# A change to a kernel

A Trainium2 kernel in raw Bass. Each change is traced through the code before it is run; then its result is given, and at the end why.

## The inputs

From the reference program:

~~~python
D_MODEL = 1024
BATCH = 1
SEQ = 256
DEPTH = 2
N_MIXERS = 2
N_A = (DEPTH + 1) // 2
N_B = DEPTH // 2
EPS = 1e-6
M_HEADS = 8
M_DV = D_MODEL // M_HEADS
M_DK = M_DV // 2
M_CHUNK = 128
GATE_CAP = 15.0
A_IN = 2 * M_HEADS * M_DK + 2 * D_MODEL + 2 * M_HEADS
G_CHUNK = 128
G_FFN = 4 * D_MODEL
G_HALF = G_FFN // 2
G_GROUP = 128
G_GROUPS = G_HALF // G_GROUP
FFN_HIDDEN = 4 * D_MODEL
DEPTH_2 = 1
CHUNK = 64
Q_BLOCK = 128
ATT_HEADS = 8
ATT_HEAD_DIM = 64
ATT_WIDTH = ATT_HEADS * ATT_HEAD_DIM
IDX_HEADS = 8
IDX_DIM = 64
TOPK_MAX = 256
REL_BUCKETS = 32
REL_MAX_DIST = 1024
CONV_CH = 512
CONV_WIDTH = 31
N_BRANCH = 2
PEER_HEADS = 8
N_KEYS = 128
N_EXPERTS = N_KEYS * N_KEYS
PEER_QDIM = 256
PEER_HALF = PEER_QDIM // 2
PEER_TOPK = 16
PEER_TOKEN_BLOCK = 128
PLE_DIM = 256
IN_WIDTHS = (ATT_WIDTH, ATT_WIDTH, ATT_WIDTH, IDX_HEADS * IDX_DIM, IDX_DIM, IDX_HEADS, 2 * CONV_CH, N_BRANCH * D_MODEL)
_drawn_inputs = setup_inputs
def setup_inputs(seed=0):
    out = dict(first_inputs(seed))
    for name, value in second_inputs(seed + 1).items():
        if name != "x":
            out[name + "_2"] = value
    return out
def setup_inputs(seed=0):
    import zlib
    import numpy as np
    out = dict(_drawn_inputs(seed))
    spreads = {}
    factors = {'b_b_in': 3.69,
     'b_ln_b': 4.771,
     'rel_bias_2': 3.916,
     'b_gate_2': 7.805,
     'q_norm_g_2': 6.201,
     'k_norm_g_2': 6.072,
     'conv_b_2': 3.092,
     'conv_ln_b_2': 4.4,
     'ple_norm_g_2': 7.224}
    for name, (base, spread) in spreads.items():
        noise = np.random.default_rng([zlib.crc32(name.encode()), seed]).standard_normal(out[name].shape)
        drawn = base * np.exp(spread * noise) if base else spread * noise
        out[name] = __import__('jax').numpy.asarray(drawn.astype(out[name].dtype))
    for name, factor in factors.items():
        out[name] = (out[name] * factor).astype(out[name].dtype)
    return out
~~~

## The kernel

This version passes the check below. Parts that the changes do not touch are left out, as marked.

~~~python
from contextlib import ExitStack
import concourse.bass as bass
from concourse import mybir
ALU = mybir.AluOpType
ACT = mybir.ActivationFunctionType
F32 = mybir.dt.float32
F32R = mybir.dt.float32r
U32 = mybir.dt.uint32
AX_X = mybir.AxisListType.X
P = 128
TOK = 256
TT = TOK // P
D = 1024
DC = D // P
# ... lines 15 to 19 left out
AH = 64
# ... lines 21 to 24 left out
PK = 16
NSEL = H * PK
NKEYS = 128
# ... lines 28 to 34 left out
GBUF = 16
HEADS = 2
SLICE = HEADS * PK
SLICES = H // HEADS
STEPS = TT * SLICES
DIAGS = 8
UNITS = [("ada0a", 4), ("ada0b", 2), ("a_qk", 2), ("a_v", 2), ("a_o", 2), ("ada0c", 2), ("ada0d", 2),
         ("ada0e", 2), ("ada1a", 2), ("a_out", 2), ("ada1b", 2), ("up0", 8), ("down0", 8), ("ada1c", 2), ("b_u", 4),
# ... lines 43 to 55 stand in the diff
def starts(table):
    out, at = {}, 0
    for name, n in table:
        out[name] = at
        at += n
    out["end"] = at
    return out
UNIT0, BLOCK0, TURN0, SPARE0 = starts(UNITS), starts(BLOCKS), starts(TURNS), starts(SPARES)
SPLIT0 = starts([(name, 2 * n * (name in SPLIT)) for name, n in UNITS])
FIRST = ("a_qk", "up0", "b_u", "up1", "qi")
# ... lines 66 to 84 stand in the diff
    g = PLACE[row]
    return ("row_summed", SUMMED[g]) if by_pe(row) else ("row_read", READ[g])
def bcast(ap, axis, n):
    v = ap.unsqueeze(axis)
    shape = list(v.shape)
    shape[axis] = n
    return v.to_broadcast(shape)
def build(nc, A, out):
    with ExitStack() as ctx:
        sems = {}
        def sem(name):
            if name not in sems:
                sems[name] = ctx.enter_context(nc.semaphore(name))
            return sems[name]
        def sb(name, shape, dt=F32):
            return ctx.enter_context(nc.sbuf_tensor(name, shape, dt))
        ring = sb("ring", [P, RING, HALF])
        modf = sb("mod", [P, 10 * D])
        xs = sb("xs", [P, TT, D])
        hT = sb("hT", [P, DC, TOK])
        ybuf = sb("ybuf", [P, TT, D])
        arena = sb("arena", [P, 12808])
# ... lines 107 to 110 left out
        ncols = sb("ncols", [P, 7, DC])
# ... lines 112 to 116 left out
        late = sb("late", [P, 12 * D])
        ident = consts[:, 0:P]
# ... lines 119 to 123 left out
        def carve(buf, start, dims):
            n = 1
            for d in dims:
                n *= d
            v = buf[:, start:start + n]
            if len(dims) == 2:
                v = v.rearrange("p (a b) -> p a b", a=dims[0])
            elif len(dims) == 3:
                v = v.rearrange("p (a b c) -> p a b c", a=dims[0], b=dims[1])
            elif len(dims) == 4:
                v = v.rearrange("p (a b c d) -> p a b c d", a=dims[0], b=dims[1], c=dims[2])
            return v
# ... lines 136 to 146 left out
        ss, std, rstd = tiny(TT), tiny(TT), tiny(TT)
# ... lines 148 to 198 left out
        fgrow = carve(modf, 4096, (D,))
# ... lines 200 to 216 left out
        ycT = carve(modf, 9216, (4, TOK))
        yct = carve(arena, 1024, (TT, CH))
        ysg = carve(arena, 3072, (TT, CH))
        clng = carve(arena, 12152, (CH,))
        clnb = carve(arena, 6400, (CH,))
        cT = carve(arena, 5376, (4, TOK))
        pqT = carve(arena, 0, (HC, TOK))
# ... lines 224 to 231 stand in the diff
        sig = carve(arena, 6144, (TT, D))
        wproj = carve(late, 10240, (2, D))
        sv = carve(modf, 6144, (H, 2, PK))
        sif = carve(modf, 6400, (H, 2, PK))
        topv = carve(modf, 6656, (H, PK))
        tjf = carve(modf, 6784, (2, H, PK))
        i12 = carve(modf, 7040, (2, H, PK))
        gateT = carve(modf, 7296, (TT, NSEL))
        dots = carve(modf, 7552, (TT, NSEL))
        actv = carve(modf, 7808, (TT, NSEL))
        siu = carve(modf, 8704, (H, 2, PK)).bitcast(U32)
        tju = carve(modf, 8960, (3, H, PK)).bitcast(U32)
        eidx = carve(modf, 9344, (TT, NSEL)).bitcast(U32)
        gmax, gsum, grec = tiny(H), tiny(H), tiny(H)
        rel_dram = nc.dram_tensor("rel_rows", (H, RELS), F32, kind="Internal").ap()
        G = ctx.enter_context(nc.psum_tensor("G", [P, 2, 2, 512], F32))
        T = ctx.enter_context(nc.psum_tensor("T", [P, 2, 512], F32))
        M = ctx.enter_context(nc.psum_tensor("M", [P, 2, 512], F32))
# ... lines 250 to 254 left out
        g_free = [sem("g_free0"), sem("g_free1")]
        t_ready = sem("t_ready")
        t_free = [sem("t_free0"), sem("t_free1")]
        m_ready, m_free = sem("m_ready"), sem("m_free")
        block = ctx.enter_context(nc.Block())
        def block_done(eng, name, i):
            what, count = signal(name, i)
            eng.wait_ge(sem(what), count)
            return BLOCK0[name] + i
        def read_out(eng, name, i):
            b = BLOCK0[name] + i
            eng.wait_ge(g_free[b % 2], b // 2 + 1)
# ... lines 267 to 274 left out
        def _(sp):
            sp.dma_start(ccol, A["c"]).then_inc(sem("l_c"), 16)
            for h in range(RING):
                sp.dma_start(ring[:, h, :], A["wpack"][h]).then_inc(raw_full[h], 16)
                if h == 2:
                    sp.dma_start(xs[:, :, :], A["x"].rearrange("(t p) d -> p t d", p=P)).then_inc(sem("x_loaded"), 16)
            with sp.Fori(1, 2 * UNIT0["end"] // RING) as i:
                for j in range(RING):
                    sp.wait_ge(raw_free[j], i)
                    sp.dma_start(ring[:, j, :], A["wpack"][RING * i + j]).then_inc(raw_full[j], 16)
            for t in range(TT):
                for nb in range(2):
                    n = slice(nb * 512, (nb + 1) * 512)
                    sp.wait_ge(sem("out_done"), 2 * t + nb + 1)
                    sp.dma_start(out[t * P:(t + 1) * P, n], xs[:, t, n]).then_inc(sem("stored"), 16)
            sp.wait_ge(sem("stored"), 64)
        @block.gpsimd
        def _(pool):
            def load(dst, src, name):
                pool.dma_start(dst, src).then_inc(sem(name), 16)
# ... lines 295 to 311 left out
            pool.wait_ge(m_free, SPARE0["rel"] + 1)
            pool.dma_start(rel_dram, relwork[0:H, :]).then_inc(sem("rel_out"), 16)
            pool.wait_ge(sem("rel_out"), 16)
            pool.wait_ge(m_free, SPARE0["pv1"] + 1)
            for k in range(2):
                load(gain0[:, k, :], A["norm_g"][0, 2 * k + 1].partition_broadcast(P), "l_gain")
            pool.wait_ge(sem("x_ready"), 2)
# ... lines 319 to 322 left out
            for n in (TURN0["norm2"] + 2, TURN0["norm2"] + 3):
                pool.wait_ge(t_free[n % 2], n // 2 + 1)
# ... lines 325 to 329 left out
            pool.wait_ge(sem("x_ready"), 4)
# ... lines 331 to 333 left out
            for n in (TURN0["norm4"] + 2, TURN0["norm4"] + 3):
                pool.wait_ge(t_free[n % 2], n // 2 + 1)
            load(bgrow[0:1, :], A["b_gate"].unsqueeze(0), "l_bgate")
            pool.wait_ge(sem("dots_done"), 3)
            load(clnb, A["conv_ln_b"].partition_broadcast(P), "l_cln")
            pool.wait_ge(m_free, SPARE0["att"])
            load(fgrow, A["ffn_norm_g"].partition_broadcast(P), "l_fg")
            for i in range(2):
                read_out(pool, "out", i)
            load(skT, A["skT"], "l_sk")
            load(ptT, A["pT"], "l_pt")
            load(wproj, A["w_ple_proj"], "l_proj")
            for g, row in enumerate(GATHERS):
# ... lines 347 to 360 stand in the diff
        def _(act):
            n_act = [0]
            def link(ins):
                n_act[0] += 1
                ins.then_inc(sem("act_step"), 1)
                act.wait_ge(sem("act_step"), n_act[0])
            made = [0]
            def split_high(q, raw, i=0):
                act.wait_ge(raw_full[raw % RING], 16 * i + 16 * (raw // RING + 1))
                if q >= 2:
                    act.wait_ge(split_used, 4 * i + (q - 1))
                nc.scalar.activation(whi[:, q % 2, :], ring[:, raw % RING, :], ACT.Copy).then_inc(hi_done, 1)
# ... lines 373 to 380 left out
            def x_high(name):
                for g in range(4):
                    n = TURN0[name] + g
                    act.wait_ge(t_free[n % 2], n // 2 + 1)
                    nc.scalar.activation(hTh[:, 2 * g:2 * g + 2, :], hT[:, 2 * g:2 * g + 2, :],
                                         ACT.Copy).then_inc(sem("x_high"), 1)
            def norm(n):
# ... lines 388 to 393 left out
                else:
                    split_one(FIRST[n], 0, 0)
                    act.wait_ge(sem("x_ready"), n)
                for t in range(TT):
                    link(nc.scalar.activation(ybuf[:, t, :], xs[:, t, :], ACT.Square, accum_out=ss[:, t:t + 1]))
                nc.scalar.activation(std, ss, ACT.Sqrt, bias=epsc, scale=1.0 / D).then_inc(sem("norm_std"), 1)
# ... lines 400 to 402 left out
                for t in range(TT):
                    nc.scalar.activation(ybuf[:, t, :], xs[:, t, :], ACT.Copy,
                                         scale=rstd[:, t:t + 1]).then_inc(sem("norm_xhat"), 1)
# ... lines 406 to 410 left out
            def post(name):
                if name == "b_out":
                    act.wait_ge(sem("gains"), 4)
                for nb in range(2):
                    b = block_done(act, name, nb)
                    nc.scalar.activation(ybuf[:, :, nb * 512:(nb + 1) * 512], G[:, b % 2, :, :],
                                         ACT.Copy).then_inc(g_free[b % 2], 1)
# ... lines 418 to 502 left out
            nc.scalar.activation(qiT, Gc(b % 2), ACT.Copy).then_inc(g_free[b % 2], 1)
            rel0 = rel8.rearrange("p a (b s) -> p (a b) s", s=P)
            def rectify(n):
                act.wait_ge(m_ready, SPARE0["dots"] + n + 1)
                if n == 0:
                    nc.scalar.activation(rel0.rearrange("p (b j) s -> p b j s", b=2), MP, ACT.Relu).then_inc(m_free, 1)
                else:
                    act.wait_ge(sem("dots_done"), n)
                    nc.scalar.activation(rel8.rearrange("p (b j) s -> p b j s", b=2),
                                         M[:, :, :].rearrange("p b (j s) -> p b j s", s=TOK),
                                         ACT.Relu).then_inc(m_free, 1)
            split("glu", 1)
            b = block_done(act, "glu", 0)
            nc.scalar.activation(aT, Gc(b % 2), ACT.Copy).then_inc(g_free[b % 2], 1)
# ... lines 517 to 519 left out
            nc.scalar.activation(gsig, Gc(b % 2), ACT.Sigmoid).then_inc(g_free[b % 2], 1)
            rectify(1)
            for n, dst in enumerate((qtok, ktok, vatt)):
                if n < 2:
                    split("qkv", n + 1)
                else:
                    for a in range(2):
                        act.wait_ge(sem("qss"), a + 1)
                        nc.scalar.activation(qroot[:, a, :, :], qss[:, a, :, :], ACT.Sqrt, bias=epsc,
                                             scale=1.0 / AH).then_inc(sem("qroot"), 1)
                    act.wait_ge(sem("glu_done"), 1)
                b = block_done(act, "qkv", n)
                nc.scalar.activation(dst, G[:, b % 2, :, :], ACT.Copy).then_inc(g_free[b % 2], 1)
                if n == 0:
                    rectify(2)
            def gate_sigmoid(nb):
                b = block_done(act, "gates", nb)
                nc.scalar.activation(gates[:, :, nb * 512:(nb + 1) * 512], G[:, b % 2, :, :],
                                     ACT.Sigmoid).then_inc(g_free[b % 2], 1)
            def exponentials(t):
                act.wait_ge(sem("lneg"), t + 1)
                for h in range(H):
                    v = logit[:, h, 0:P * (t + 1)]
                    nc.scalar.activation(v, v, ACT.Exp, bias=lneg[:, t, h:h + 1],
                                         accum_out=lsum[:, t, h:h + 1]).then_inc(sem("probs"), 1)
# ... lines 545 to 552 left out
                nc.scalar.activation(lnstd[:, t:t + 1], mv[:, t, 1:2], ACT.Sqrt, bias=epsc).then_inc(sem("cln_std"), 1)
            act.wait_ge(sem("cln"), 2)
            nc.scalar.activation(ysg, yct, ACT.Sigmoid).then_inc(sem("ysg"), 1)
            for u in range(2):
                split("out", u)
                if u == 0:
                    x_high("mix_c")
# ... lines 560 to 569 stand in the diff
                act.wait_ge(sem("norm_rstd"), 6)
                nc.scalar.activation(psc[t][:, 4 * s:4 * s + 4, :], M8[:, 0:4, :], ACT.Copy,
                                     scale=rstd[:, t:t + 1]).then_inc(m_free, 1)
            def gate_exp(q):
                act.wait_ge(sem("topv"), q + 1)
                v = topv[:, q % SLICES * HEADS:(q % SLICES + 1) * HEADS, :]
                nc.scalar.activation(v, v, ACT.Exp).then_inc(sem("gate_exp"), 1)
            def expert_gelu(q):
                t, s = divmod(q, SLICES)
                act.wait_ge(sem("row_read"), READ[PLACE[0, t, (s + 1) * SLICE - 1]])
                n = slice(s * SLICE, (s + 1) * SLICE)
                nc.scalar.activation(actv[:, t, n], dots[:, t, n], ACT.Gelu_apprx_tanh).then_inc(sem("gelu"), 1)
            def spread(q):
# ... lines 583 to 619 stand in the diff
                pe.wait_ge(raw_full[h % RING], 16 * (h // RING + 1))
                return ring[:, h % RING, :].rearrange("p (k n) -> p k n", k=DC)
            def block_free(b):
                if b >= 2:
                    pe.wait_ge(g_free[b % 2], b // 2)
            def product(dst, lhs, rhs, first=True, last=True):
                for k in range(DC):
                    ins = nc.tensor.matmul(dst, lhs(k), rhs(k), start=(first and k == 0), stop=(last and k == DC - 1))
                return ins
# ... lines 629 to 640 left out
            def split_half(kind, b, half, q):
                wh, wl = [buf[:, q % 2, :].rearrange("p (k n) -> p k n", k=DC) for buf in (whi, wlo)]
                for piece in range(2):
                    if kind is cols:
                        dst = G[:, b % 2, piece, half * 256:(half + 1) * 256]
                        part = slice(piece * P, (piece + 1) * P)
# ... lines 647 to 649 left out
                    else:
                        dst = G[:, b % 2, half, piece * TOK:(piece + 1) * TOK]
                        part = slice(piece * P, (piece + 1) * P)
# ... lines 653 to 658 left out
            def simple(kind, xT, name, n=None, u0=0):
                for i in range(u0, u0 + (n or dict(UNITS)[name])):
                    b = BLOCK0[name] + i
                    block_free(b)
                    for half in range(2):
# ... lines 664 to 667 left out
                        else:
                            kind(b, half, raw(h), xT).then_inc(raw_free[h % RING], 1)
            def x_split(name):
                pe.wait_ge(sem("x_low"), 4 * (X_SPLIT.index(name) + 1))
            def long_sum(b, xT, h0, parts):
                block_free(b)
                for half in range(2):
                    for g in range(parts):
                        h = h0 + half * parts + g
                        cols(b, half, raw(h), xT, DC * g, g == 0, g == parts - 1).then_inc(raw_free[h % RING], 1)
            def turn(name, g, pieces):
                n = TURN0[name] + g
                if n >= 2:
                    pe.wait_ge(t_free[n % 2], n // 2)
                for s, piece in enumerate(pieces):
                    ins = piece(T[:, n % 2, s * P:(s + 1) * P])
                ins.then_inc(t_ready, 1)
            def turned(name, count):
                last = TURN0[name] + count - 1
                for n in (last, last - 1):
                    if n >= 0:
                        pe.wait_ge(t_free[n % 2], n // 2 + 1)
            def flipped(src):
                return lambda dst: nc.tensor.transpose(dst[0:src.shape[1], :], src, ident)
# ... lines 692 to 850 left out
            def gate_product(nb):
                b = BLOCK0["gates"] + nb
                block_free(b)
                for half in range(2):
                    h, c0 = 2 * (UNIT0["gates"] + nb) + half, 512 * nb + 256 * half
                    w = raw(h)
                    for t in range(TT):
                        dst = G[:, b % 2, t, 256 * half:256 * (half + 1)]
# ... lines 859 to 870 left out
            def logits(i, t, h0, nh):
                spare("logit", i)
                keys = P * (t + 1)
                for h in range(h0, h0 + nh):
                    r = slice(64 * (h % 2), 64 * (h % 2) + 64)
                    s = (h - h0) // 2
                    dst = M[:, h % 2, s * keys:(s + 1) * keys]
# ... lines 878 to 880 left out
                ins.then_inc(m_ready, 1)
# ... lines 882 to 903 left out
            ins.then_inc(m_ready, 1)
# ... lines 905 to 907 left out
            pe.wait_ge(m_free, SPARE0["att"] + 1)
            for name, xT in (("att", attT), ("conv", cT)):
# ... lines 910 to 914 left out
                for nb in range(2):
# ... lines 916 to 919 left out
                    for t in range(TT):
                        for k in range(4):
                            ins = nc.tensor.matmul(G[:, b % 2, t, :], xT[:, k, t * P:(t + 1) * P], w[:, k, :],
                                                   start=(k == 0), stop=(k == 3))
                    ins.then_inc(raw_free[h % RING], 1)
            pe.wait_ge(sem("mixed_c"), 2)
            turn_stream("mix_c", ybuf)
            x_split("mix_c")
            simple(cols, hT, "out")
            for i in range(2):
                read_out(pe, "out", i)
# ... lines 931 to 937 stand in the diff
                for j in range(4):
                    ins = nc.tensor.matmul(M8[:, j, :], pqT[:, 4 * s + j, t * P:(t + 1) * P], skT[:, 4 * s + j, :],
# ... lines 940 to 1002 stand in the diff
            n_dve = [0]
            def link(ins):
                n_dve[0] += 1
                ins.then_inc(sem("dve_step"), 1)
                dve.wait_ge(sem("dve_step"), n_dve[0])
            def turn_done(name, g):
                n = TURN0[name] + g
                dve.wait_ge(t_ready, n + 1)
                return n % 2
            def spare_done(name, i=0):
                dve.wait_ge(m_ready, SPARE0[name] + i + 1)
            def spare_read(ins, name, i=0):
                ins.then_inc(m_free, 1)
                dve.wait_ge(m_free, SPARE0[name] + i + 1)
            def block_read(ins, name, i):
                ins.then_inc(g_free[(BLOCK0[name] + i) % 2], 1)
            def copies(name, groups):
                for g, dst in enumerate(groups):
                    p = turn_done(name, g)
                    V.tensor_copy(dst, T[:, p, :]).then_inc(t_free[p], 1)
            made = [0]
            def split_low(q, raw, i=0):
                dve.wait_ge(hi_done, 4 * i + (q + 1))
                V.tensor_tensor(wlo[:, q % 2, :], ring[:, raw % RING, :], whi[:, q % 2, :].bitcast(F32),
                                ALU.subtract).then_inc(raw_free[raw % RING], 1)
# ... lines 1028 to 1035 left out
            def x_parts(name, evac):
                for g in range(5):
                    if g < 4:
                        evac(g)
                    if g > 0:
                        c = slice(2 * g - 2, 2 * g)
                        dve.wait_ge(sem("x_high"), 4 * X_SPLIT.index(name) + g)
                        V.tensor_tensor(hTl[:, c, :], hT[:, c, :], hTh[:, c, :].bitcast(F32),
                                        ALU.subtract).then_inc(sem("x_low"), 1)
            def turned_in(name):
                def evac(g):
                    p = turn_done(name, g)
                    V.tensor_copy(hT[:, 2 * g:2 * g + 2, :].rearrange("p c n -> p (c n)"), T[:, p, :]).then_inc(t_free[p], 1)
                x_parts(name, evac)
            def modulations(name):
# ... lines 1051 to 1055 left out
                for i in range(dict(UNITS)[name]):
                    b = block_done(dve, name, i)
                    m, k = (first + i) // 2, (first + i) % 2
                    part = mod_part(l, m)[:, k * 512:(k + 1) * 512]
# ... lines 1060 to 1070 left out
            def gain_row(l, half):
                dve.wait_ge(sem("l_gain"), 32 * (l + 1))
                part = mod_part(l, 3 * half + 2)
                V.tensor_tensor(part, part, (gain0, gain1)[l][:, half, :], ALU.mult).then_inc(sem("gains"), 1)
                dve.wait_ge(sem("gains"), 2 * l + half + 1)
            def norm(n, filler=None):
# ... lines 1077 to 1087 left out
                def evac(g):
                    p = turn_done(f"norm{n}", g)
                    for c in (2 * g, 2 * g + 1):
                        src = T[:, p, (c % 2) * TOK:(c % 2 + 1) * TOK]
# ... lines 1092 to 1106 left out
            def post(p):
# ... lines 1108 to 1110 left out
                row = mod_part(l, 3 * half + 2)
# ... lines 1112 to 1117 left out
                ins.then_inc(sem("x_ready"), 1)
# ... lines 1119 to 1315 left out
            def conv(c0, w0, w1):
                for w in range(w0, w1):
                    for c in (c0, c0 + 1):
                        src = upad[:, c, w:w + TOK]
# ... lines 1320 to 1327 left out
            for i, (t, h0, nh) in enumerate(((0, 0, 8), (1, 0, 4), (1, 4, 4))):
                split(*(("glu", 1), ("qkv", 0), ("qkv", 1))[i])
                dve.wait_ge(m_free, SPARE0["dots"] + i + 1)
                for h in range(nh):
                    src = rel0 if t == 0 else rel8
# ... lines 1333 to 1409 left out
            spare_read(V.tensor_copy(attT.rearrange("p c (t n) -> p t c n", t=TT), MP), "att")
            for g in range(2):
                p = turn_done("conv_tok", g)
                V.tensor_copy(yct[:, :, 2 * g * P:(2 * g + 2) * P].rearrange("p t (c n) -> p t c n", c=2),
                              T[:, p, :].rearrange("p (c t n) -> p t c n", c=2, t=TT)).then_inc(t_free[p], 1)
            for g in range(2):
                n = TURN0["conv_tok"] + g
                dve.wait_ge(t_free[n % 2], n // 2 + 1)
            dve.wait_ge(sem("l_cln"), 32)
            for t in range(TT):
# ... lines 1420 to 1426 left out
                V.tensor_tensor(v, v, clnb, ALU.add).then_inc(sem("cln"), 1)
# ... lines 1428 to 1440 left out
                block_read(V.tensor_tensor(g, G[:, b % 2, :, :], g, ALU.mult), "conv", nb)
            for i in range(2):
                read_out(dve, "conv", i)
            for nb in range(2):
                y = ybuf[:, :, nb * 512:(nb + 1) * 512]
                V.tensor_tensor(y, y, gates[:, :, D + nb * 512:D + (nb + 1) * 512], ALU.add).then_inc(sem("mixed_c"), 1)
            turned_in("mix_c")
            split("out", 1)
            for nb in range(2):
                b = block_done(dve, "out", nb)
                x = xs[:, :, nb * 512:(nb + 1) * 512]
# ... lines 1452 to 1459 stand in the diff
                    for j, (vals, idx, src) in enumerate(rows):
                        if step:
                            dve.wait_ge(sem("dve_step"), start + (step - 1) * per + j + 1)
                        e = slice(8 * (step // 3), 8 * (step // 3) + 8)
                        if step in (0, 3):
                            ins = V.max(vals[:, e], src)
                        elif step in (1, 4):
                            ins = V.max_index(idx[:, e], vals[:, e], src)
# ... lines 1468 to 1472 left out
            def key_top(t, r0, n):
                top16([(sv[:, r // 2, r % 2, :], siu[:, r // 2, r % 2, :], psc[t][:, r, :]) for r in range(r0, r0 + n)])
            def pair_top(h0, n):
                top16([(topv[:, h, :], tju[:, 0, h, :], cand[:, h, :, :].rearrange("p a b -> p (a b)"))
                       for h in range(h0, h0 + n)])
            def pairs(h0=0, n=H):
                h = slice(h0, h0 + n)
                link(V.tensor_copy(sif[:, h, :, :], siu[:, h, :, :]))
                link(V.tensor_tensor(cand[:, h, :, :], bcast(sv[:, h, 0, :], 3, PK), bcast(sv[:, h, 1, :], 2, PK), ALU.add))
            def places(h0=0, n=H):
                h = slice(h0, h0 + n)
                link(V.tensor_scalar(tju[:, 1, h, :], tju[:, 0, h, :], 4, None, ALU.logical_shift_right))
                link(V.tensor_scalar(tju[:, 2, h, :], tju[:, 0, h, :], PK - 1, None, ALU.bitwise_and))
                link(V.tensor_copy(tjf[:, :, h, :], tju[:, 1:3, h, :]))
            def sub_key(c, h0=0, n=H):
                h = slice(h0, h0 + n)
                link(V.tensor_tensor(cand[:, h, :, :], bcast(tjf[:, c, h, :], 3, PK), bcast(bcast(iota16, 1, PK), 1, n),
# ... lines 1490 to 1521 stand in the diff
                dve.wait_ge(sem("gate_exp"), q + 1)
                link(V.tensor_reduce(gsum[:, h], topv[:, h, :], AX_X, ALU.add))
                link(V.reciprocal(grec[:, h], gsum[:, h]))
                link(V.tensor_tensor(gateT[:, t, n].rearrange("p (h k) -> p h k", h=HEADS), topv[:, h, :],
                                     bcast(grec[:, h], 2, PK), ALU.mult))
                dve.wait_ge(sem("gelu"), q + 1)
# ... lines 1528 to 1581 stand in the diff
            embed_add(1)
def kernel(**inputs):
    import numpy as np
    import concourse.bacc as bacc
    from concourse.bass_utils import run_bass_kernel_spmd
    v = {k: np.asarray(a) for k, a in inputs.items()}
    def chunks(w):
# ... lines 1589 to 1640 left out
    A = {k: nc.dram_tensor(f"in_{k}", a.shape, F32, kind="ExternalInput").ap() for k, a in given.items()}
# ... lines 1642 to 1645 left out
~~~

## The check

Each version is built for the chip and then run in the instruction-level simulator with its race detector on. The run must end, and the outputs must be finite and agree with the reference within bounds. A version can fail by a data race, a semaphore race, a deadlock, NaN or inf, wrong values, a read of memory that it has not written, or a refusal by the build. The simulator fills memory that was never written with NaN and refuses most reads of bytes that still belong to an earlier tile.

## Change 1, to the kernel above

~~~diff
--- before.py
+++ after.py
@@ -43,13 +43,13 @@
          ("b_v", 4), ("ada1d", 2), ("ada1e", 2), ("b_out", 4), ("ada1f", 2), ("up1", 8), ("down1", 8), ("qi", 1),
          ("glu", 2), ("qkv", 3), ("gates", 4), ("att", 1), ("conv", 1), ("out", 2), ("peer_q", 8), ("ple", 2)]
 SPLIT = ("a_qk", "a_v", "a_o", "a_out", "up0", "b_u", "b_v", "up1", "qi", "qkv", "glu", "out")
-FEWER = {"down0": 2, "down1": 2, "b_out": 2, "att": 2, "conv": 2, "ple": 4}
+FEWER = {"down0": 2, "down1": 2, "b_out": 2, "att": 2, "conv": 2}
 BLOCKS = [(name, FEWER.get(name, n)) for name, n in UNITS]
 ADA = {"ada0a": (0, 0), "ada0b": (0, 4), "ada0c": (0, 6), "ada0d": (0, 8), "ada0e": (0, 10), "ada1a": (1, 0),
        "ada1b": (1, 2), "ada1c": (1, 4), "ada1d": (1, 8), "ada1e": (1, 10), "ada1f": (1, 6)}
 TURNS = [("norm0", 4), ("k_tok", 1), ("n_loc", 1), ("scoreT", 4), ("qn", 1), ("mix_a", 4),
          ("norm1", 4), ("norm2", 4), ("norm3", 4), ("norm4", 4), ("qT", 2), ("kT", 2), ("probT", 6),
-         ("conv_tok", 2), ("convT", 2), ("mix_c", 4), ("norm5", 4), ("norm6", 4)]
+         ("conv_tok", 2), ("convT", 2), ("mix_c", 4), ("norm5", 4)]
 SPARES = [("rel", 1), ("gates", 1), ("cum", 1), ("rb", 2), ("score", 2), ("c_loc", 1), ("pv0", 1),
           ("qc", 1), ("pv1", 1), ("sv", 4), ("kiwi", 1), ("dots", 3), ("logit", 3), ("att", 1),
           ("psc", STEPS)]
@@ -66,19 +66,18 @@
 RAW_OF = [2 * UNIT0[name] + i for name, n in UNITS if name in SPLIT for i in range(2 * n)]
 X_SPLIT = ["norm0", "mix_a", "norm1", "norm2", "norm3", "norm4", "mix_c"]
 def signal(name, i):
-    if name == "ple":
-        return ("proj_done", "ple_gate")[i % 2], (i // 2 + 1) * (1 + i % 2)
     units = {"down0": 4, "down1": 4, "b_out": 2, "att": 0.5, "conv": 0.5}.get(name, 1)
     halves = int(2 * units * (i + 1))
     if name in SPLIT:
         return "split_used", SPLIT0[name] + halves
     h = 2 * UNIT0[name] + halves - 1
     return f"raw_free{h % RING}", h // RING + 1
-GATHERS = [(kind, q // SLICES, q % SLICES * SLICE + n) for step in range(STEPS + 1) for kind, q in ((0, step), (1, step - 1))
-           if 0 <= q < STEPS for n in range(SLICE)]
+GATHERS = [(kind, q // SLICES, q % SLICES * SLICE + n) for step in range(STEPS + 1) for n in range(SLICE)
+           for kind, q in ((0, step), (1, step - 1)) if 0 <= q < STEPS]
 PLACE = {row: g for g, row in enumerate(GATHERS)}
 def by_pe(row):
-    return row[0] == 1
+    kind, t, n = row
+    return kind == 1 and not (t == TT - 1 and n >= NSEL - SLICE and n % 2 == 0)
 READ = [sum(not by_pe(row) for row in GATHERS[:g + 1]) for g in range(len(GATHERS))]
 SUMMED = [sum(by_pe(row) for row in GATHERS[:g + 1]) for g in range(len(GATHERS))]
 def row_used(row):
@@ -224,8 +223,9 @@
         skT = carve(arena, 4096, (HC, NKEYS))
         psc = [carve(arena, 6144, (HC, NKEYS)), carve(late, 8192, (HC, NKEYS))]
         cand = carve(arena, 8192, (H, PK, PK))
-        h2 = carve(arena, 10240, (TT, D))
-        gbufs = [carve(modf, 0, (4, D)), carve(late, 0, (4, D)), carve(late, 4096, (4, D)), carve(arena, 0, (4, D))]
+        rowbufs = [carve(buf, 512 * k, (2, 512)) for buf, n in ((modf, 8), (late, 16)) for k in range(0, n, 2)]
+        rowbufs += [carve(arena, 10240 + k, (2, 512)) for k in (0, D)]
+        rowbufs += [ybuf[:, t, :].rearrange("p (a n) -> p a n", a=2) for t in range(TT)]
         diags = cB
         eqc = carve(modf, 4096, (H, PK, PK))
         ptT = carve(modf, 8192, (2, TOK))
@@ -347,14 +347,12 @@
                 kind, t, n = row
                 if kind == 0 and n % SLICE == 0:
                     pool.wait_ge(sem("eidx_ready"), t * SLICES + n // SLICE + 1)
-                if g == 12:
-                    pool.wait_ge(m_ready, SPARE0["psc"] + STEPS)
                 if g >= GBUF:
                     what, count = row_used(GATHERS[g - GBUF])
                     pool.wait_ge(sem(what), count)
                 j = g % GBUF
                 nc.gpsimd.indirect_dma_start(
-                    out=gbufs[j // 4][:, j % 4, :], out_offset=None, in_=(A["peer_u"], A["peer_v"])[kind],
+                    out=rowbufs[j].rearrange("p a n -> p (a n)"), out_offset=None, in_=(A["peer_u"], A["peer_v"])[kind],
                     in_offset=bass.IndirectOffsetOnAxis(ap=eidx[:, t, n:n + 1], axis=0),
                 ).then_inc(sem(f"row{j}"), 16)
         @block.scalar
@@ -560,10 +558,10 @@
             norm(5)
             def queries(q):
                 t, s = divmod(q, SLICES)
-                b = block_done(act, "peer_q", q)
+                block_done(act, "peer_q", q)
                 nc.scalar.activation(pqT[:, 4 * s:4 * s + 4, t * P:(t + 1) * P],
-                                     G[:, b % 2, 0, :].rearrange("p (c n) -> p c n", n=P),
-                                     ACT.Copy).then_inc(g_free[b % 2], 1)
+                                     T[:, q % 2, :].rearrange("p (c n) -> p c n", n=P),
+                                     ACT.Copy).then_inc(sem("query_read"), 1)
             def sub_scores(q):
                 t, s = divmod(q, SLICES)
                 act.wait_ge(m_ready, SPARE0["psc"] + q + 1)
@@ -583,37 +581,40 @@
                 t, s = divmod(q, SLICES)
                 act.wait_ge(sem("weighted"), q + 1)
                 for n in range(s * SLICE, (s + 1) * SLICE):
+                    if not by_pe((1, t, n)):
+                        continue
                     k = SUMMED[PLACE[1, t, n]] - 1
                     if k >= DIAGS:
                         act.wait_ge(sem("row_summed"), k - DIAGS + 1)
                     nc.scalar.activation(diags[:, k % DIAGS, :], ident, ACT.Copy,
                                          scale=actv[:, t, n:n + 1]).then_inc(sem("diag_made"), 1)
-            def embed(t):
+            def embed_square(t):
                 act.wait_ge(sem("x_ready"), 5 + t)
-                link(nc.scalar.activation(ybuf[:, t, :], xs[:, t, :], ACT.Square, accum_out=ss[:, t:t + 1]))
+                link(nc.scalar.activation(sig[:, t, :], xs[:, t, :], ACT.Square, accum_out=ss[:, t:t + 1]))
                 nc.scalar.activation(std[:, t:t + 1], ss[:, t:t + 1], ACT.Sqrt, bias=epsc,
                                      scale=1.0 / D).then_inc(sem("norm_std"), 1)
+            def embed_sigmoid(t):
                 act.wait_ge(sem("norm_rstd"), 7 + t)
-                b = BLOCK0["ple"] + 2 * t + 1
                 for nb in range(2):
                     act.wait_ge(sem("ple_gate"), 2 * t + nb + 1)
-                    nc.scalar.activation(sig[:, t, nb * 512:(nb + 1) * 512], G[:, b % 2, nb, :],
-                                         ACT.Sigmoid, scale=rstd[:, t:t + 1]).then_inc(g_free[b % 2] if nb else sem("gate_half"), 1)
+                    nc.scalar.activation(sig[:, t, nb * 512:(nb + 1) * 512], T[:, nb, :],
+                                         ACT.Sigmoid, scale=rstd[:, t:t + 1]).then_inc(sem("ple_sig"), 1)
             for q in range(STEPS):
                 queries(q)
                 sub_scores(q)
             gate_exp(0)
-            gate_exp(1)
-            expert_gelu(0)
-            for q in range(1, STEPS):
+            for q in range(STEPS):
                 if q + 1 < STEPS:
                     gate_exp(q + 1)
                 expert_gelu(q)
-                spread(q - 1)
-                if q == SLICES:
-                    embed(0)
-            spread(STEPS - 1)
-            embed(1)
+                spread(q)
+                if q == SLICES - 1:
+                    embed_square(0)
+                if q == SLICES + 1:
+                    embed_sigmoid(0)
+            for t in range(1, TT):
+                embed_square(t)
+                embed_sigmoid(t)
         @block.tensor
         def _(pe):
             def raw(h):
@@ -931,7 +932,7 @@
             turn_stream("norm5", xs)
             def sub_scores(q):
                 t, s = divmod(q, SLICES)
-                read_out(pe, "peer_q", q)
+                pe.wait_ge(sem("query_read"), q + 1)
                 if q == 0:
                     pe.wait_ge(sem("l_sk"), 16)
                 spare("psc", q)
@@ -940,63 +941,72 @@
                                            start=True, stop=True)
                 ins.then_inc(m_ready, 1)
             for q in range(STEPS):
-                b = BLOCK0["peer_q"] + q
-                block_free(b)
+                if q >= 2:
+                    pe.wait_ge(sem("query_read"), q - 1)
                 for half in range(2):
                     h = 2 * (UNIT0["peer_q"] + q) + half
                     w = raw(h)
                     for c in range(2):
-                        ins = product(G[:, b % 2, 0, (2 * half + c) * P:(2 * half + c + 1) * P],
+                        ins = product(T[:, q % 2, (2 * half + c) * P:(2 * half + c + 1) * P],
                                       lambda k: w[:, k, c * P:(c + 1) * P],
                                       lambda k: hT[:, k, q // SLICES * P:(q // SLICES + 1) * P])
                     ins.then_inc(raw_free[h % RING], 1)
                 if q != 1:
                     sub_scores(max(q - 1, 0))
             sub_scores(STEPS - 1)
-            def sum_rows(q):
-                t, s = divmod(q, SLICES)
-                if q == SLICES:
-                    pe.wait_ge(sem("x_ready"), 5)
-                for n in range(s * SLICE, (s + 1) * SLICE):
-                    g = PLACE[1, t, n]
-                    k = SUMMED[g] - 1
-                    pe.wait_ge(sem(f"row{g % GBUF}"), 16 * (g // GBUF + 1))
-                    pe.wait_ge(sem("diag_made"), k + 1)
-                    for nb in range(2):
-                        ins = nc.tensor.matmul(M[:, nb, :], diags[:, k % DIAGS, :],
-                                               gbufs[g % GBUF // 4][:, g % 4, nb * 512:(nb + 1) * 512],
-                                               start=(n == 0), stop=(n == NSEL - 1))
-                    ins.then_inc(sem("row_summed"), 1)
+            def sum_row(t, n):
+                g = PLACE[1, t, n]
+                k = SUMMED[g] - 1
+                pe.wait_ge(sem(f"row{g % GBUF}"), 16 * (g // GBUF + 1))
+                pe.wait_ge(sem("diag_made"), k + 1)
+                for nb in range(2):
+                    ins = nc.tensor.matmul(M[:, nb, :], diags[:, k % DIAGS, :], rowbufs[g % GBUF][:, nb, :],
+                                           start=(n == 0), stop=(n == NSEL - 1))
+                ins.then_inc(sem("row_summed"), 1)
             def embed_proj(t):
                 if t == 0:
                     pe.wait_ge(sem("l_pt"), 16)
                     pe.wait_ge(sem("l_proj"), 16)
-                b = BLOCK0["ple"] + 2 * t
-                block_free(b)
+                    pe.wait_ge(sem("row_read"), READ[PLACE[0, 0, NSEL - 1]])
+                else:
+                    pe.wait_ge(sem("proj_read"), 2)
                 for nb in range(2):
                     for k in range(2):
-                        ins = nc.tensor.matmul(G[:, b % 2, nb, :], ptT[:, k, t * P:(t + 1) * P],
+                        ins = nc.tensor.matmul(G[:, 0, nb, :], ptT[:, k, t * P:(t + 1) * P],
                                                wproj[:, k, nb * 512:(nb + 1) * 512], start=(k == 0), stop=(k == 1))
                 ins.then_inc(sem("proj_done"), 1)
-            def embed_gate(t):
+            def embed_turn(t):
                 pe.wait_ge(sem("x_ready"), 5 + t)
-                for g in range(2):
-                    turn("norm6", 2 * t + g, [flipped(xs[:, t, c * P:(c + 1) * P]) for c in range(4 * g, 4 * g + 4)])
-                turned("norm6", 2 * t + 2)
-                b = BLOCK0["ple"] + 2 * t + 1
-                block_free(b)
-                for h in range(4):
-                    w = raw(2 * UNIT0["ple"] + h)
-                    ins = product(G[:, b % 2, h // 2, h % 2 * 256:(h % 2 + 1) * 256],
-                                  lambda k: hT[:, k, t * P:(t + 1) * P], lambda k: w[:, k, :])
-                    if h % 2:
-                        ins.then_inc(sem("ple_gate"), 1)
-            for t in range(TT):
-                for s in range(SLICES):
-                    if s == SLICES - 1:
-                        embed_proj(t)
-                    sum_rows(t * SLICES + s)
-                embed_gate(t)
+                dst = (T[:, :, :], G[:, 1, :, :])[t]
+                for c in range(DC):
+                    ins = nc.tensor.transpose(dst[:, c // 4, c % 4 * P:(c % 4 + 1) * P], xs[:, t, c * P:(c + 1) * P], ident)
+                ins.then_inc(sem("x_turned"), 1)
+            def embed_gate(t, h):
+                if h == 0:
+                    pe.wait_ge(sem("x_cols"), t + 1)
+                w = raw(2 * UNIT0["ple"] + h)
+                ins = product(T[:, h // 2, h % 2 * 256:(h % 2 + 1) * 256],
+                              lambda k: hT[:, k, t * P:(t + 1) * P], lambda k: w[:, k, :])
+                if h % 2:
+                    ins.then_inc(sem("ple_gate"), 1)
+            for q in range(STEPS):
+                t, s = divmod(q, SLICES)
+                if q == SLICES:
+                    pe.wait_ge(sem("x_ready"), 5)
+                for n in range(SLICE):
+                    if (q, n) == (4, 4):
+                        embed_proj(0)
+                    elif (q, n) == (4, 8):
+                        embed_turn(0)
+                    elif (q, n) in ((4, 24), (4, 28), (5, 4), (5, 8)):
+                        embed_gate(0, {24: 0, 28: 1, 4: 2, 8: 3}[n])
+                    elif (q, n) == (7, 4):
+                        embed_proj(1)
+                    if by_pe((1, t, s * SLICE + n)):
+                        sum_row(t, s * SLICE + n)
+            embed_turn(1)
+            for h in range(4):
+                embed_gate(1, h)
         @block.vector
         def _(dve):
             V = nc.vector
@@ -1452,8 +1462,10 @@
                 block_read(V.tensor_tensor(x, x, G[:, b % 2, :, :], ALU.add), "out", nb)
             norm(5)
             def expert_input(t):
-                link(V.scalar_tensor_tensor(out=h2[:, t, :], in0=xs[:, t, :], scalar=rstd[:, t:t + 1], in1=fgrow,
-                                            op0=ALU.mult, op1=ALU.mult))
+                for nb in range(2):
+                    n = slice(nb * 512, (nb + 1) * 512)
+                    link(V.scalar_tensor_tensor(out=G[:, t, nb, :], in0=xs[:, t, n], scalar=rstd[:, t:t + 1],
+                                                in1=fgrow[:, n], op0=ALU.mult, op1=ALU.mult))
             def top16(rows):
                 start, per = n_dve[0], len(rows)
                 for step in range(5):
@@ -1490,32 +1502,43 @@
                                      ALU.is_equal))
                 link(V.tensor_tensor(eqc[:, h, :, :], cand[:, h, :, :], bcast(sif[:, h, c, :], 2, PK), ALU.mult))
                 link(V.tensor_reduce(i12[:, c, h, :], eqc[:, h, :, :], AX_X, ALU.add))
-            def choose(q):
+            def choose(q, part):
                 t, s = divmod(q, SLICES)
                 h = slice(s * HEADS, (s + 1) * HEADS)
-                dve.wait_ge(m_free, SPARE0["psc"] + q + 1)
-                key_top(t, 2 * HEADS * s, 2 * HEADS)
-                pairs(HEADS * s, HEADS)
-                pair_top(HEADS * s, HEADS)
-                places(HEADS * s, HEADS)
-                sub_key(0, HEADS * s, HEADS)
-                sub_key(1, HEADS * s, HEADS)
-                V.scalar_tensor_tensor(out=eidx[:, t, s * SLICE:(s + 1) * SLICE],
-                                       in0=i12[:, 0, h, :].rearrange("p h k -> p (h k)"), scalar=float(NKEYS),
-                                       in1=i12[:, 1, h, :].rearrange("p h k -> p (h k)"),
-                                       op0=ALU.mult, op1=ALU.add).then_inc(sem("eidx_ready"), 1)
-                link(V.tensor_copy(gmax[:, h], topv[:, h, 0]))
-                V.tensor_tensor(topv[:, h, :], topv[:, h, :], bcast(gmax[:, h], 2, PK), ALU.subtract).then_inc(sem("topv"), 1)
+                if part == 0:
+                    dve.wait_ge(m_free, SPARE0["psc"] + q + 1)
+                    key_top(t, 2 * HEADS * s, 2 * HEADS)
+                elif part == 1:
+                    pairs(HEADS * s, HEADS)
+                    pair_top(HEADS * s, HEADS)
+                else:
+                    places(HEADS * s, HEADS)
+                    sub_key(0, HEADS * s, HEADS)
+                    sub_key(1, HEADS * s, HEADS)
+                    V.scalar_tensor_tensor(out=eidx[:, t, s * SLICE:(s + 1) * SLICE],
+                                           in0=i12[:, 0, h, :].rearrange("p h k -> p (h k)"), scalar=float(NKEYS),
+                                           in1=i12[:, 1, h, :].rearrange("p h k -> p (h k)"),
+                                           op0=ALU.mult, op1=ALU.add).then_inc(sem("eidx_ready"), 1)
+                    link(V.tensor_copy(gmax[:, h], topv[:, h, 0]))
+                    V.tensor_tensor(topv[:, h, :], topv[:, h, :], bcast(gmax[:, h], 2, PK),
+                                    ALU.subtract).then_inc(sem("topv"), 1)
             def row_in(row):
                 g = PLACE[row]
                 dve.wait_ge(sem(f"row{g % GBUF}"), 16 * (g // GBUF + 1))
-                return gbufs[g % GBUF // 4][:, g % 4, :]
-            def expert_dots(q, n0=0, n1=SLICE):
-                t, s = divmod(q, SLICES)
-                for n in range(s * SLICE + n0, s * SLICE + n1):
-                    row = row_in((0, t, n))
-                    V.scalar_tensor_tensor(out=row, in0=row, scalar=1.0, in1=h2[:, t, :], op0=ALU.mult, op1=ALU.mult,
-                                           accum_out=dots[:, t, n:n + 1]).then_inc(sem("row_read"), 1)
+                return rowbufs[g % GBUF]
+            def expert_dot(t, n):
+                row = row_in((0, t, n))
+                V.scalar_tensor_tensor(out=row, in0=row, scalar=1.0, in1=G[:, t, :, :], op0=ALU.mult, op1=ALU.mult,
+                                       accum_out=dots[:, t, n:n + 1]).then_inc(sem("row_read"), 1)
+            def expert_sum(t, n):
+                row = row_in((1, t, n))
+                if n == NSEL - SLICE:
+                    ins = V.tensor_scalar(T[:, :, :], row, actv[:, t, n:n + 1], None, ALU.mult)
+                else:
+                    dve.wait_ge(sem("row_read"), READ[PLACE[1, t, n - 2]])
+                    ins = V.scalar_tensor_tensor(out=T[:, :, :], in0=row, scalar=actv[:, t, n:n + 1], in1=T[:, :, :],
+                                                 op0=ALU.mult, op1=ALU.add)
+                ins.then_inc(sem("row_read"), 1)
             def expert_weights(q):
                 t, s = divmod(q, SLICES)
                 h, n = slice(s * HEADS, (s + 1) * HEADS), slice(s * SLICE, (s + 1) * SLICE)
@@ -1528,54 +1551,54 @@
                 V.tensor_tensor(actv[:, t, n], actv[:, t, n], gateT[:, t, n], ALU.mult).then_inc(sem("weighted"), 1)
                 dve.wait_ge(sem("weighted"), q + 1)
             def peer_done(t):
-                dve.wait_ge(sem("row_summed"), NSEL * (t + 1))
-                V.tensor_tensor(xs[:, t, :], xs[:, t, :], M[:, :, :].rearrange("p b n -> p (b n)"), ALU.add).then_inc(sem("x_ready"), 1)
+                x = xs[:, t, :].rearrange("p (a n) -> p a n", a=2)
+                if t == TT - 1:
+                    dve.wait_ge(sem("row_read"), READ[-1])
+                    link(V.tensor_tensor(x, x, T[:, :, :], ALU.add))
+                dve.wait_ge(sem("row_summed"), SUMMED[PLACE[1, t, NSEL - 1]])
+                V.tensor_tensor(x, x, M[:, :, :], ALU.add).then_inc(sem("x_ready"), 1)
             def embed_norm(t):
                 dve.wait_ge(sem("norm_std"), 7 + t)
                 V.reciprocal(rstd[:, t:t + 1], std[:, t:t + 1]).then_inc(sem("norm_rstd"), 1)
             def embed_turned(t):
+                dve.wait_ge(sem("x_turned"), t + 1)
+                src = (T[:, :, :], G[:, 1, :, :])[t]
                 for g in range(2):
-                    p = turn_done("norm6", 2 * t + g)
                     c = slice(4 * g, 4 * g + 4)
-                    V.tensor_tensor(hT[:, c, t * P:(t + 1) * P], T[:, p, :].rearrange("p (c n) -> p c n", c=4),
-                                    bcast(ncols[:, 6, c], 2, P), ALU.mult).then_inc(t_free[p], 1)
+                    ins = V.tensor_tensor(hT[:, c, t * P:(t + 1) * P], src[:, g, :].rearrange("p (c n) -> p c n", c=4),
+                                          bcast(ncols[:, 6, c], 2, P), ALU.mult)
+                ins.then_inc(sem("x_cols"), 1)
             def embed_add(t):
-                b = block_done(dve, "ple", 2 * t)
+                dve.wait_ge(sem("proj_done"), t + 1)
                 for nb in range(2):
                     n = slice(nb * 512, (nb + 1) * 512)
-                    if nb == 0:
-                        dve.wait_ge(sem("gate_half"), t + 1)
-                    else:
-                        read_out(dve, "ple", 2 * t + 1)
-                    ins = V.tensor_tensor(sig[:, t, n], G[:, b % 2, nb, :], sig[:, t, n], ALU.mult)
-                    if nb == 0:
-                        link(ins)
-                    else:
-                        block_read(ins, "ple", 2 * t)
-                        read_out(dve, "ple", 2 * t)
+                    dve.wait_ge(sem("ple_sig"), 2 * t + nb + 1)
+                    V.tensor_tensor(sig[:, t, n], G[:, 0, nb, :], sig[:, t, n], ALU.mult).then_inc(sem("proj_read"), 1)
+                    dve.wait_ge(sem("proj_read"), 2 * t + nb + 1)
                     V.tensor_tensor(xs[:, t, n], xs[:, t, n], sig[:, t, n], ALU.add).then_inc(sem("out_done"), 1)
             dve.wait_ge(sem("l_fg"), 16)
             dve.wait_ge(sem("norm_rstd"), 6)
             for t in range(TT):
                 expert_input(t)
-            choose(0)
-            choose(1)
+            for part in range(3):
+                choose(0, part)
             for q in range(STEPS):
-                if q == SLICES + 1:
-                    expert_dots(q, 0, 4)
-                    peer_done(0)
-                    expert_dots(q, 4, 12)
-                    embed_norm(0)
-                    expert_dots(q, 12, 20)
-                    embed_turned(0)
-                    expert_dots(q, 20)
-                else:
-                    expert_dots(q)
+                t, s = divmod(q, SLICES)
+                for n in range(SLICE):
+                    if n in (0, 8, 16) and q + 1 < STEPS:
+                        choose(q + 1, n // 8)
+                    if (q, n) == (5, 4):
+                        peer_done(0)
+                    elif (q, n) == (5, 12):
+                        embed_norm(0)
+                    elif (q, n) == (5, 20):
+                        embed_turned(0)
+                    elif (q, n) == (7, 4):
+                        embed_add(0)
+                    expert_dot(t, s * SLICE + n)
                 expert_weights(q)
-                if q + 2 < STEPS:
-                    choose(q + 2)
-                if q == SLICES + 1:
-                    embed_add(0)
+            for n in range(NSEL - SLICE, NSEL, 2):
+                expert_sum(TT - 1, n)
             peer_done(1)
             embed_turned(1)
             embed_norm(1)
~~~

### Trace

1. The diff, in order.
- Tables: "ple" leaves FEWER, "norm6" leaves TURNS, and `signal` loses its ple branch. GATHERS now interleaves kinds 0 and 1 row by row. `by_pe` leaves 16 rows of the last slice to VectorE.
- Buffers: `h2` and `gbufs` go. `rowbufs` has 16 slots in modf, late, arena and ybuf.
- Pool: the `g == 12` wait goes.
- ScalarE: queries are read from T with `query_read`. `embed` becomes `embed_square` (after q == 3) and `embed_sigmoid` (after q == 5). `spread(q)` moves into its own trip.
- TensorE: queries go to T, the row sums go row by row, and the embed pieces are interleaved. New semaphores are `query_read`, `proj_read`, `x_turned`, `x_cols`, `ple_sig`.
- VectorE: expert input goes to G, `choose` has three parts, `expert_sum` uses T, and `peer_done(0)` sits at (5, 4).

2. Constants. PK is 16 and PEER_HEADS gives H = 8, HEADS = 2, so SLICE = 32, SLICES = 4, STEPS = 8, NSEL = 128. The literal steps 4, 5 and 7 in the new code fit this.

3. Row slots. Eight slots of 1024 words in `late` at 0..8191 end where psc[1] starts. Four in modf cover 0..4095, below fgrow and eqc at 4096. Two in arena cover 10240..12287, above cand's end at 10239. Two are ybuf. That is 4 + 8 + 2 + 2 = 16 = GBUF. Is ybuf still in use when g = 14 is issued? The first gather waits `eidx_ready` 1, which follows `norm_rstd` 6 and so the norm5 squares; those are the last printed ybuf accesses, since norm5 is turned from xs. The slots close.

4. Operands. `expert_dot` has in0 in SBUF and in1 = `G[:, t, :, :]`, one PSUM tensor input, fp32, out in SBUF. `expert_sum` reads a SBUF row and T, and writes T in fp32. The Trainium skill's PSUM page allows VectorE one PSUM tensor input and 4-byte writes. Both are legal.

5. G banks. `expert_input(t)` fills G[:, t]. `embed_proj(0)` overwrites G[:, 0] only after `row_read` reaches READ of (0, 0, 127), so every t = 0 dot is finished. `embed_turn(1)` overwrites G[:, 1] after `x_ready` 6, which follows all t = 1 dots. No overlap.

6. T banks. Queries alternate T[:, q % 2], and the product of q waits `query_read` q - 1, which covers the reader of q - 2. `embed_turn(0)` comes after `sub_scores(7)`, which waited for 8. `embed_gate(0, 0)` waits `x_cols` 1, after VectorE read the turned x. `expert_sum` starts after `embed_add(0)` at (7, 4), which waited for `ple_sig` 2. T is free each time.

7. Gather ring against the row order. In step 5 the gather of (0, t=1 slice 1, n) follows (1, slice 0, n-1), whose slot frees once (1, slice 0, n-9) is summed. TensorE stops at (4, 24) for `x_cols` 1, from VectorE at (5, 20). VectorE dot 19 needs v row 10 summed, and 23 have been. This pairing alone would not block.

8. First trips on ScalarE. `gate_exp(0)`; at q = 0 `gate_exp(1)` needs `topv` 2, from `choose(1, 2)` at VectorE n = 16 of q = 0. Then `expert_gelu(0)` needs the 32 dots, and `spread(0)` needs `weighted` 1. `expert_weights(0)` waits `gate_exp` 1 and `gelu` 1, both available. `spread` holds at 8 diagonals until TensorE sums, while the gathers of step 1 supply v rows beside u rows consumed by VectorE q = 1. Progress holds for q = 0, 1, 2.

9. ScalarE at q = 3: `gate_exp(4)` brings that semaphore to 5; `expert_gelu(3)` brings `gelu` to 4; `spread(3)` follows `weighted` 4 and finishes as TensorE sums t = 0's last slice. Next comes `if q == SLICES - 1: embed_square(0)`, which begins with `act.wait_ge(sem("x_ready"), 5 + t)`, that is 5. Only after it does trip q = 4 issue `gate_exp(5)` and `expert_gelu(4)`.

10. Who brings `x_ready` to 5? `post` increments once per call, at function level, and there are four posts: `norm(n)` waits for n, and the pool waits for 2 and 4. The "out" section increments `g_free` and no `x_ready` in the printed lines. So the value is 4 before the experts, and the fifth is `peer_done(0)`, consistent with the pair 5 + t. TensorE's wait for 5 at q == SLICES, guarding M against restart, relies on the same meaning.

11. Can VectorE reach `peer_done(0)`? It stands at `(q, n) == (5, 4)`. Before q = 5 VectorE must finish q = 4: 32 dots, `choose(5, ·)`, then `expert_weights(4)`. The dots have their u rows: the gathers of step 4 interleave v rows of slice 3, which TensorE sums. Then `expert_weights(4)` waits `gate_exp` 5, which is met, and `dve.wait_ge(sem("gelu"), q + 1)`, that is 5. The only increment of `gelu` is in `expert_gelu`, and four have been issued. The fifth stands behind `embed_square(0)` on ScalarE's in-order stream.

12. Is there another way out? ScalarE waits for `x_ready` 5 from VectorE at (5, 4); VectorE waits for `gelu` 5 from ScalarE at q = 4. TensorE waits at q == 4 for `x_ready` 5 as well. No third engine increments either semaphore in the printed lines. In the version before, `embed(0)` came at q == SLICES after `expert_gelu(4)`, so `gelu` 5 preceded the wait; the move by one trip closes the cycle.

13. Remaining places, briefly. `sig[:, 0]` over psc[0] is written after `x_ready` 5, past all t = 0 key searches. The M accumulation starts at n = 0 and stops at n = 127, which is odd and stays with TensorE. Neither yields an earlier failure.

14. Weighing. The cycle of steps 9 to 12 depends on no timing and is met half-way through the expert steps. Everything before it appears ordered. The expected result is that the run stops with ScalarE, VectorE and TensorE waiting.

Verdict before the run: it deadlocks (chance of passing: 3 in 100).

### Result

The version deadlocked.

~~~text
DeadlockException: Deadlock detected!
simulate(): machine quiescent with 14 timeline(s) still parked — deadlock:
  Core 0: DVE waits for ACT, ACT waits for DVE.
  The program has branches, so an instruction said to be still to come may never run.
  Core 0: DVE is stuck at I-11551 (TensorTensor, kernel.py:1551): gelu (Sem198) is 4 and must be >= 5. ACT I-3081 (Activation, kernel.py:579) would add 1, but comes 6 instructions after I-3075, where ACT is stuck; 3 more instructions would add to it.
  Core 0: ACT is stuck at I-3075 
~~~

## Trying a fix

Steps 9 to 12 found it: the printed message has VectorE at `gelu` 4 of 5 while ScalarE, parked at I-3075, has `expert_gelu(4)` 6 instructions on; its ACT line is cut. The square must follow that gelu yet precede `spread(4)`, whose last diagonals depend on `norm_std` 7.

~~~diff
--- before.py
+++ after.py
@@ -608,7 +608,7 @@
                     gate_exp(q + 1)
                 expert_gelu(q)
+                if q == SLICES:
+                    embed_square(0)
                 spread(q)
-                if q == SLICES - 1:
-                    embed_square(0)
                 if q == SLICES + 1:
                     embed_sigmoid(0)
~~~

With `gelu` 5 issued first, VectorE reaches (5, 4) on rows whose slots are already free, and `x_ready` 5 releases the square before `spread(4)`. VectorE then passes `embed_norm(0)` at (5, 12), so gathers continue; TensorE sums through n = 23 before waiting for `x_cols`, enough for all 32 diagonals. Later waits also close on paper. The risk is a race in the never-reached tail using T and G. Chance of passing: 82 in 100.

The patched version passed the check.

The run confirms that the patched version ends with right values and no race; it was not run on a chip. It cures the cycle and takes no check away. It gives up the early place of the square, which now follows `expert_gelu(4)`; `spread(4)` stands behind `embed_square(0)`, and so behind `peer_done(0)`, as it did in change 1. The rest of the change stays. The place before `spread(q)` rests on a count over the printed lines; no run tested it against one after. With the square after `spread(4)`, VectorE would stop at (5, 12) with dots 0 to 11 done, the gathers would stop before u row 20, and TensorE would sum v rows 0 to 19 only. The diagonal for n = 28 needs v row 20 summed.

## Why change 1 failed

Each engine's instructions and waits stand in program order, so a wait holds back every increment behind it; the message shows this where it places the missing `gelu` increment 6 instructions after the one at which ACT is stuck. Before the change, `embed(0)` came at q == SLICES, behind `expert_gelu(4)`. The Trainium skill's page on debugging hangs lists an unsatisfiable set of semaphore waits as a cause of hangs, so a chip would hang too (not run).

The trace in hindsight. The forecast was right, by the right cause. Steps 9 to 12 decided it.

Step 7 is false in its count: "and 23 have been". TensorE stops before n = 24, so v rows 0 to 23 are summed, which is 24 rows. Dot 19 still needs only row 10, so the conclusion stands.

Step 10's count of four posts, and step 3's claim about the last use of `ybuf`, rest partly on left-out lines. The patched version keeps the row slots, the T and G uses and the interleaved gathers unchanged, so the check raised nothing against them. No second fault showed.

To carry over. When a change moves a semaphore wait to an earlier place in an engine's stream, walk the producing engine back from the increment and check that it needs nothing the waiting engine issues only after that wait.
